# A change to a kernel

A Trainium2 kernel in raw Bass. Each change is traced through the code before it is run; then its result is given, and at the end why.

## The inputs

From the reference program:

~~~python
D_MODEL = 1024
BATCH = 1
SEQ = 1024
DEPTH = 1
GRID_W = 64
CTX_LEN = 256
H_A = 8
KV_A = 2
G_A = H_A // KV_A
DH_A = 64
WINDOW = 128
BLOCK = 128
BAND = BLOCK + 2 * WINDOW
H_B = 8
NOPE_B = 64
ROPE_B = 32
V_B = 64
Q_RANK = 384
KV_RANK = 256
MLA_SCALE = (NOPE_B + ROPE_B) ** -0.5
W_QA = H_A * DH_A
W_KA = KV_A * DH_A
W_VA = KV_A * DH_A
IN_WIDTHS = (W_QA, W_KA, W_VA, Q_RANK, KV_RANK, ROPE_B)
IN_DIM = sum(IN_WIDTHS)
SPLIT_POINTS = tuple(int(v) for v in np.cumsum(IN_WIDTHS)[:-1])
MIX_DIM = H_A * DH_A + H_B * V_B
N_EXPERTS = 16
CAP_FACTOR = 2
D_FF = 512
ROPE_BASE = 10000.0
EPS = 1e-6
CHUNK = 64
GDN_HEADS = 4
GDN_DK = 128
GDN_DV = 128
GDN_CONV = 4
ATT_HEADS = 8
ATT_DH = 64
ATT_BAND = 9
REL_CLIP = 128
D_FF_2 = 2816
FFN_CONV = 3
KEY_A = GDN_HEADS * GDN_DK
VAL_A = GDN_HEADS * GDN_DV
WIDTH_B = ATT_HEADS * ATT_DH
IN_SIZES = (KEY_A, KEY_A, VAL_A, VAL_A, GDN_HEADS, GDN_HEADS,
            WIDTH_B, WIDTH_B, WIDTH_B, D_MODEL, D_MODEL)
D_IN = sum(IN_SIZES)
def setup_inputs(seed=0):
    out = dict(first_inputs(seed))
    for name, value in second_inputs(seed + 1).items():
        if name != "x":
            out[name + "_2"] = value
    return out
def setup_inputs(seed=0):
    import zlib
    import numpy as np
    out = dict(_drawn_inputs(seed))
    spreads = {}
    factors = {'ctx': 2.696,
     'b_mod': 6.66,
     'norm_attn': 8.0,
     'norm_ffn': 6.896,
     'sink': 8.0,
     'q_norm': 8.0,
     'kv_norm': 8.0,
     'w_q_up': 2.856,
     'norm_mix_w_2': 4.714,
     'gdn_norm_w_2': 7.558,
     'norm_ffn_w_2': 13.36,
     'conv_ffn_b_2': 14.256,
     'norm_final_w_2': 7.48,
     'rel_bias_2': 3.419}
    for name, (base, spread) in spreads.items():
        noise = np.random.default_rng([zlib.crc32(name.encode()), seed]).standard_normal(out[name].shape)
        drawn = base * np.exp(spread * noise) if base else spread * noise
        out[name] = __import__('jax').numpy.asarray(drawn.astype(out[name].dtype))
    for name, factor in factors.items():
        out[name] = (out[name] * factor).astype(out[name].dtype)
    return out
~~~

## The kernel

This version passes the check below. Parts that the changes do not touch are left out, as marked.

~~~python
import numpy as np
import concourse.bass as bass
from concourse import mybir
F32 = mybir.dt.float32
BF16 = mybir.dt.bfloat16
U32 = mybir.dt.uint32
I32 = mybir.dt.int32
ALU = mybir.AluOpType
ACT = mybir.ActivationFunctionType
AX = mybir.AxisListType
P = 128
D = 1024
KD = D // P
SEQ, CTX = 1024, 256
NT, NC = SEQ // P, CTX // P
NK = NT + NC
BANK = 512
EPS = 1e-6
NEG = -1e30
HA, GA_, DA = 8, 4, 64
HB, NOPE, ROPE, VB_ = 8, 64, 32, 64
QKB = NOPE + ROPE
QR, KVR = 384, 256
# ... lines 24 to 26 left out
NE, CAP, FF = 16, 128, 512
KF = FF // P
GH, GDK = 4, 128
CHUNK = 64
HS, DS = 8, 64
LEAD = 512
# ... lines 33 to 36 left out
        self.eng, self.sem, self.n = eng, sem, 0
    def put(self, ins):
        ins.then_inc(self.sem, 1)
        self.n += 1
# ... lines 41 to 52 left out
    def sem(self, name):
        self.mine.append(self.nc.alloc_semaphore(name))
        return self.mine[-1]
    def kept_sem(self, name):
        return self.nc.alloc_semaphore(name)
# ... lines 58 to 61 left out
    def area(self, name, at, *shape, dtype=F32, parts=P):
        n = int(np.prod(shape)) * (2 if dtype == BF16 else 4) // 4
        assert at + n <= self.words, (name, at, n, self.words)
        return self.nc.alloc_sbuf_tensor_at(name, [parts, *shape], dtype, offset=self.base + 4 * at)
    def bank(self, b, n=BANK):
        return self.ps[:, BANK * b:BANK * b + n]
# ... lines 68 to 82 left out
        def _(act):
            for i in range(0, len(groups), 2):
                pieces, target, scale, shift = groups[i]
                act.wait_ge(tp, i + 1)
                src = c.ps[0:target.shape[0], BANK * (i % 8):BANK * (i % 8) + P * len(pieces)]
                nc.scalar.activation(target, src, ACT.Identity, scale=1.0 if scale is None else scale,
                                     bias=0.0 if shift is None else shift).then_inc(by_act, 1)
# ... lines 90 to 104 left out
        last = nc.tensor.matmul(out[32 * (q % 4):32 * (q % 4) + 32, :], silu[:, q, :], w[:, q, :], start=q < 4, stop=q >= 4, skip_group_check=True)
# ... lines 106 to 109 left out
    cleared, silu, sums, copied, columns, link, scales = (c.sem(f"mod_{s}") for s in ("cleared", "silu", "sums", "copied", "columns", "link", "scales"))
    squared, rooted, inverted, normed, turned, by_act, by_dve = (
        c.sem(f"rows_{s}") for s in ("squared", "rooted", "inverted", "normed", "turned", "by_act", "by_dve"))
# ... lines 113 to 195 left out
    mm, vec, copied, sq, scaled, sd, rs, link, turn = (c.sem(f"in_{s}") for s in
                                                       ("product", "rotated", "copied", "squares", "scaled", "root", "recip", "banks", "link"))
    squared, rooted, inverted, normed, turned, by_act, by_dve = (
        c.sem(f"late_rows_{s}") for s in ("squared", "rooted", "inverted", "normed", "turned", "by_act", "by_dve"))
# ... lines 200 to 210 left out
    def factors(i):
        t0, n, q = groups[i]
        return (k.scale_a if t0 < NT else k.scale_ac)[:, q:q + 1], k.mod[:, q, t0 // NT:t0 // NT + 1]
# ... lines 214 to 318 left out
            def turned_out(slot):
                i = 2 * slot + 1
                dve.wait_ge(turned, i + 1)
                scale, shift = factors(i)
                nc.vector.tensor_scalar(target(i), bank_of(i), scale, shift, ALU.mult, ALU.add).then_inc(by_dve, 1)
# ... lines 324 to 363 left out
            def turned_out(slot):
                i = 2 * slot
                act.wait_ge(turned, i + 1)
                scale, shift = factors(i)
                nc.scalar.activation(target(i), bank_of(i), ACT.Identity, scale=scale, bias=shift).then_inc(by_act, 1)
# ... lines 369 to 403 left out
    mm, act_done, vec, kr, link = (c.sem(f"up{which}_{s}") for s in ("product", "copied", "rotated", "shared", "link"))
# ... lines 405 to 458 left out
            def _(pool):
                src = k.kr_key[:, :, :].unsqueeze(2).to_broadcast([P, NK, HB, ROPE])
                for t in range(n):
                    nc.gpsimd.tensor_copy(k.b_tok[:, t, :, NOPE:QKB], src[:, t]).then_inc(kr, 1)
                pool.wait_ge(kr, n)
# ... lines 464 to 466 left out
        self.masks, self.sink, self.bias = masks, sink, bias
        self.tiles = len(values[0])
def attend_pairs(c, k, name, pairs, bufs, bias_in=None, before=None):
    nc = c.nc
    scored, apart, negmax, exped, sunk, inverted, evened, turned, out_act, out_dve, mixed, taken, link = (
        c.sem(f"{name}_{s}") for s in ("scored", "apart", "negmax", "exped", "sunk", "inverted", "evened", "turned", "out_act", "out_dve",
                                       "mixed", "taken", "link"))
# ... lines 474 to 476 left out
    pieces, of_pair, by = [], [], [0, 0]
# ... lines 478 to 488 left out
        at = SET * BANK * (u % 2) + e * second(u) + a
        return c.ps[:, at:at + m]
    def both(u):
        at = SET * BANK * (u % 2)
# ... lines 493 to 506 left out
        at = BANK * (TURN + use_of_piece[g] % 2)
# ... lines 508 to 511 left out
    with nc.Block(no_gpsimd_drain=True) as block:
# ... lines 513 to 577 left out
        def _(dve):
# ... lines 579 to 586 left out
            for s in range(-2, n + 1):
                u = s + 2
                if u < n:
# ... lines 590 to 597 left out
                    else:
# ... lines 599 to 603 left out
                        for e in range(2):
                            step.put(nc.vector.tensor_tensor_reduce(out=pre[:, u % 2, e, 0:m], in0=scores(u, e, 0, m), in1=pair.bias[e],
                                                                    scale=1.0, scalar=NEG, op0=ALU.add, op1=ALU.max,
                                                                    accum_out=st[:, 0, e:e + 1]))
# ... lines 608 to 620 left out
        def _(pool):
            for s, pair in enumerate(pairs):
                m = P * pair.tiles
                pool.wait_ge(inverted, s + 1)
                for e in range(2):
                    nc.gpsimd.tensor_tensor(prob[:, s % 3, e, 0:m], prob[:, s % 3, e, 0:m], col[:, s % 4, 0, e:e + 1].to_broadcast([P, m]),
                                            ALU.mult).then_inc(evened, 1)
        @block.scalar
        def _(act):
            for s in range(-2, n):
# ... lines 631 to 633 left out
                if u < n:
                    pair, st = pairs[u], col[:, u % 4]
                    act.wait_ge(negmax, u + 1)
                    if pair.sink is not None:
                        nc.scalar.activation(st[:, 4, :], st[:, 3, :], ACT.Exp).then_inc(sunk, 1)
                    if u >= 3:
                        act.wait_ge(turned, of_pair[u - 3][-1] + 1)
                    m = P * pair.tiles
# ... lines 642 to 648 stand in the diff
    prob, probT, col = bufs
    n, W, HALF = 2 * len(heads), NK * P, NK // 2
# ... lines 651 to 654 left out
        at = W * (u % 2)
# ... lines 656 to 662 left out
        at = BANK * (TURN + (3 * u + i) % 2)
        return c.ps[:, at:at + P * PART[i][1]]
    def turned_out(eng, u, i):
        if i == 1:
            eng.wait_ge(out_dve, u + 1)
        else:
            eng.wait_ge(out_act, 2 * u + (1 if i == 0 else 2))
    def place(u, i):
# ... lines 671 to 678 stand in the diff
                g = 3 * u + i
                if g >= 2:
                    turned_out(pe, (g - 2) // 3, (g - 2) % 3)
# ... lines 682 to 686 left out
            def mix(p, half):
# ... lines 688 to 694 left out
                for j in range(HALF * half, HALF * half + HALF):
                    for e in range(2):
                        last = nc.tensor.matmul(out[64 * e:64 * e + 64, :], heads[p].values[e][j],
                                                probT[:, p % 2, e, P * j:P * j + P], start=j == 0, stop=j == NK - 1,
                                                skip_group_check=True)
                if half == 1:
                    last.then_inc(mixed, 1)
# ... lines 702 to 749 left out
        def _(act):
            for s in range(-2, n):
# ... lines 752 to 757 left out
                if u < n:
# ... lines 759 to 762 left out
                    nc.scalar.activation(prob[:, u % 3, :], scores(u), ACT.Exp, bias=st[:, 0, u % 2:u % 2 + 1],
                                         accum_out=st[:, 1, u % 2:u % 2 + 1]).then_inc(exped, 1)
# ... lines 765 to 767 left out
def first_attention(c, k, d, upto=99):
    nc = c.nc
    g = lambda t: list(range(t, t + 4))
    F = k.F
# ... lines 772 to 775 left out
    k.junk = k.tmp
    k.w_in_in = [c.sem(f"w_in_in{i}") for i in range(3)]
    k.w_out_in = [c.kept_sem(f"w_out_in{i}") for i in range(2)]
    k.late_in = c.sem("late_constants_in")
    k.tile_in = [c.kept_sem(f"tile_in{t}") for t in range(NK)]
# ... lines 781 to 810 left out
    k.OT = c.area("OT", F + 38832, KD, SEQ)
    bufs = (c.area("prob", F + 30464, 3, 2, 5 * P), c.area("probT", F + 34304, 2, 10 * P), c.area("softmax_columns", F + 36864, 4, 5, 2), None)
# ... lines 813 to 816 left out
    for j in range(4):
        for qt in range(NT):
# ... lines 819 to 834 left out
            pairs.append(Pair([k.qT_a[64 * e:64 * e + 64, j, P * qt:P * qt + P] for e in range(2)], keys,
                              [[k.v_a[:, t, 64 * e:64 * e + 64] for t in tiles] for e in range(2)],
                              k.OT[:, j, P * qt:P * qt + P], masks,
# ... lines 838 to 844 stand in the diff
    transpose_groups(c, "turn_qb", groups, k.ident)
    k.v_b = c.area("v_b", F + 14400, NK, 512)
    project_up(c, k, d, "kv")
    k.kT_b = c.area("kT_b", F + 19520, HB, NK * P, parts=QKB)
    groups = [([k.b_tok[:, t, h, :] for t in ts], k.kT_b[:, h, P * ts[0]:P * ts[0] + P * len(ts)], None, None)
              for ts in ([0, 1, 2, 3], [4, 5, 6, 7], [8, 9]) for h in range(HB)]
    transpose_groups(c, "turn_kb", groups, k.ident)
    bufs = (c.area("prob_b", F + 5440, 3, NK * P), c.area("probT_b", F + 9280, 2, 2, NK * P), c.area("softmax_columns_b", F, 4, 3, 2))
# ... lines 853 to 867 stand in the diff
    x1, xn, h2T, junk, stat = k.x1, k.xn, k.h2T, k.junk, k.stat
    aff, affT, vals, idxs, idxf, rev, cols, sel = k.route
    wg, wu, wd = k.expert_w
# ... lines 871 to 876 stand in the diff
        @block.sync
# ... lines 878 to 897 stand in the diff
            sp.dma_start(wd[1][:, :, :], d["w_down"][1]).then_inc(k.wd_in[1], 16)
            sp.wait_ge(slab_summed, 2)
            sp.wait_ge(y_out, 16 * NT)
            sp.dma_start(wg[2][:, :, :], d["w_gate"][2]).then_inc(k.wg_in[2], 16)
            sp.dma_start(wu[2][:, :, :], d["w_up"][2]).then_inc(k.wg_in[2], 16)
# ... lines 903 to 916 stand in the diff
                if t:
                    pe.wait_ge(h_by_act, t)
                    pe.wait_ge(h_by_dve, t)
                for q in range(KD):
                    last = nc.tensor.transpose(c.ps[:, 4 * BANK + P * q:4 * BANK + P * q + P], xn[:, t % 4, P * q:P * q + P], k.ident[:, :])
                last.then_inc(turned, 1)
            def rate(t):
                pe.wait_ge(h_by_act, t + 1)
                pe.wait_ge(h_by_dve, t + 1)
# ... lines 926 to 929 left out
                for q in range(KD):
                    last = nc.tensor.matmul(rated_rows(t)[32 * (q % 4):32 * (q % 4) + 32, :], k.w_router[:, q, :], h2T[:, t % 2, q, :],
                                            start=q < 4, stop=q >= 4, skip_group_check=True)
                last.then_inc(rated, 1)
            def pick(t):
# ... lines 935 to 954 stand in the diff
            last.then_inc(lists, 1)
# ... lines 956 to 962 stand in the diff
                nc.tensor.matmul(c.bank(2 + i), k.ident[:, :], k.gate_f[:, BANK * i:BANK * i + BANK], start=True, stop=False)
                nc.tensor.matmul(c.bank(2 + i), k.pick_all[:, :], k.gate_part[i][:, :], start=False, stop=True).then_inc(gate_made, 1)
            pe.wait_ge(ranked, 1)
            for i, (at, src) in enumerate(((0, vals), (0, idxf), (32, rev[0]), (32, rev[1]))):
# ... lines 967 to 969 left out
        def _(act):
            def turned_out(t):
                act.wait_ge(turned, t + 1)
                if t >= 2:
                    act.wait_ge(rated, t - 1)
                for q in range(4):
                    last = nc.scalar.activation(h2T[:, t % 2, q, :], c.ps[:, 4 * BANK + P * q:4 * BANK + P * q + P], ACT.Identity,
                                                scale=k.scale_f[:, q:q + 1], bias=k.mod[:, 16 + q, 0:1])
                last.then_inc(h_by_act, 1)
            def exponents(b):
                act.wait_ge(shifted, b + 1)
                a = aff[:, :, 32 * b:32 * b + NE]
                nc.scalar.activation(a, a, ACT.Exp).then_inc(exped, 1)
            def routed_out(t):
                act.wait_ge(rated, t + 1)
# ... lines 985 to 1006 stand in the diff
                act.wait_ge(slab_summed, i + 1)
                nc.scalar.activation(k.gate_part[i][:, :], c.bank(i), ACT.Identity).then_inc(slab_out, 1)
            for i in range(2):
                act.wait_ge(gate_made, i + 1)
                nc.scalar.activation(k.gate_f[:, BANK * i:BANK * i + BANK], c.bank(2 + i), ACT.Identity).then_inc(gate_out, 1)
# ... lines 1012 to 1029 stand in the diff
                    dve.wait_ge(rated, t - 1)
                for q in range(4, 8):
                    last = nc.vector.tensor_scalar(h2T[:, t % 2, q, :], c.ps[:, 4 * BANK + P * q:4 * BANK + P * q + P], k.scale_f[:, q:q + 1],
                                                   k.mod[:, 16 + q, 0:1], ALU.mult, ALU.add)
                last.then_inc(h_by_dve, 1)
            def normed_tile(t):
                dve.wait_ge(rooted, t + 1)
                nc.vector.reciprocal(stat[:, 2, t:t + 1], stat[:, 1, t:t + 1]).then_inc(inverted, 1)
                dve.wait_ge(inverted, t + 1)
# ... lines 1039 to 1041 left out
                nc.vector.tensor_scalar(xn[:, t % 4, :], x1[:, t, :], stat[:, 2, t:t + 1], None, ALU.mult).then_inc(normed, 1)
            def soften(b, part):
                a, s = aff[:, :, 32 * b:32 * b + NE], cols[:, :, 4 * b:4 * b + 4]
                wide = lambda x: x.unsqueeze(2).to_broadcast([P, 4, NE])
                if part == 0:
                    dve.wait_ge(logits, 4 * b + 4)
# ... lines 1048 to 1052 left out
                else:
                    dve.wait_ge(exped, b + 1)
                    step(nc.vector.reduce_sum(s[:, 1, :], a, AX.X))
# ... lines 1056 to 1084 stand in the diff
            step(nc.vector.tensor_copy(idxf[0:NE, :], idxs[0:NE, :]))
            dve.sem_inc(ranked, 1)
            dve.wait_ge(listed, 4)
# ... lines 1088 to 1095 left out
def experts(c, k, d):
# ... lines 1097 to 1101 left out
    wg, wu, wd = k.expert_w
    with nc.Block(no_gpsimd_drain=True) as block:
        @block.sync
        def _(sp):
            sp.dma_start(k.norm_rows[:, :], d["norm_final"]).then_inc(k.norm_rows_in, 16)
            for e in range(3, NE):
                sp.wait_ge(s["hidden"], e - 2)
                sp.dma_start(wg[e % 3][:, :, :], d["w_gate"][e]).then_inc(k.wg_in[e % 3], 16)
# ... lines 1110 to 1221 left out
                nc.vector.tensor_tensor(h[:, :], c.bank(3), act_out[:, :], ALU.mult).then_inc(s["gated"], 1)
# ... lines 1223 to 1227 left out
def join_blocks(c, k, d, loads, x, xw, junk, stat, hT, w_z, w_ba, ring, ring_in, ba_rows, z, w_v, T, T3):
    nc = c.nc
    squared, weighed, weighed_sq, rooted, inverted, scaled, passed, rooted2, inverted2, normed, turned, by_act, by_dve = (
        c.sem(f"join_{s}") for s in ("squared", "weighed", "weighed_squared", "rooted", "inverted", "scaled", "passed", "rooted2", "inverted2",
                                     "normed", "turned", "by_act", "by_dve"))
    x_out, mix_in = [c.sem(f"x2_out{i}") for i in range(NT)], c.sem("norm_mix_in")
    rows_summed, ba_made, ba_out, ba_picked = c.sem("z_rows_summed"), c.sem("ba_made"), c.sem("ba_out"), c.sem("ba_picked")
    product, copied, gated, stored = (c.sem(f"z_{s}") for s in ("product", "copied", "weighed", "stored"))
    B11, B12, B21, B22 = (hT[:, 4 * a:4 * a + 4, BANK * b:BANK * b + BANK] for a in range(2) for b in range(2))
    with nc.Block(no_gpsimd_drain=True) as block:
# ... lines 1238 to 1262 left out
            def roots(t):
                act.wait_ge(squared, t + 1)
                nc.scalar.activation(stat[:, 1, t:t + 1], stat[:, 0, t:t + 1], ACT.Sqrt, bias=k.eps[:, 0:1]).then_inc(rooted, 1)
# ... lines 1266 to 1268 left out
            def turned_out(t):
                act.wait_ge(turned, t + 1)
                for q in range(4):
                    last = nc.scalar.activation(hT[:, q, P * t:P * t + P], turned_at(t, q), ACT.Identity, scale=k.norm_mix[:, q:q + 1])
                last.then_inc(by_act, 1)
# ... lines 1274 to 1319 left out
            def turned_out(t):
                dve.wait_ge(turned, t + 1)
                if t == 0:
                    dve.wait_ge(mix_in, 16)
                for q in range(4, KD):
                    last = nc.vector.tensor_scalar(hT[:, q, P * t:P * t + P], turned_at(t, q), k.norm_mix[:, q:q + 1], None, ALU.mult)
                last.then_inc(by_dve, 1)
# ... lines 1327 to 1354 left out
        def _(pe):
            def turn(t):
# ... lines 1357 to 1396 left out
def first_experts(c, k, d):
    nc, F = c.nc, k.F
    k.x1 = c.area("x1", F + 9216, NT, D)
    k.xn = c.area("xn", F + 17408, 4, D)
    k.h2T = c.area("h2T", F + 21504, 2, KD, P)
    at = F + 23552
    k.route = (c.area("aff", at, 4, 32 + NE), c.area("affT", at + 192, BANK, parts=32 + NE), c.area("top_vals", at + 704, CAP, parts=32 + NE),
               c.area("top_idx", at + 832, CAP, dtype=U32, parts=32 + NE), c.area("top_idx_f", at + 960, CAP, parts=32 + NE),
               [c.area(f"turned_back{i}", at + 1088 + 128 * i, CAP, parts=32 + NE) for i in range(2)], c.area("route_cols", at + 1344, 3, NT),
               c.area("pairs", at + 1368, 6, NE))
    k.w_router, k.rated, k.pick16 = c.area("w_router", at + 1464, KD, 32), c.area("rated_rows", at + 1720, 2, P), c.area("pick16", at + 1976, NE)
# ... lines 1408 to 1413 stand in the diff
    k.y_dram = nc.dram_tensor("expert_sums", (SEQ, D), F32).ap()
    k.norm_rows_in = c.kept_sem("norm_rows_in")
    k.wg_in, k.wd_in = [c.sem(f"wg_in{i}") for i in range(3)], [c.sem(f"wd_in{i}") for i in range(3)]
# ... lines 1417 to 1425 left out
    k.w_z, k.w_z_in = c.area("w_z", F + 5680, KD, 512), c.kept_sem("w_z_in")
# ... lines 1427 to 1434 left out
class Filler:
# ... lines 1436 to 1438 left out
        self.product, self.copied = c.sem("side_product"), c.sem("side_copied")
# ... lines 1440 to 1443 left out
        at = max(self.points.values(), default=0)
# ... lines 1445 to 1447 left out
    def multiply(self, pe, key):
        nc = self.c.nc
        while self.n < self.points[key]:
            f, half, q = self.n // 16, self.n // 8 % 2, self.n % 8
# ... lines 1452 to 1462 left out
    def copy_out(self, act, key):
        nc = self.c.nc
        while 8 * (self.out + 1) <= self.points[key]:
            u = self.out
            f, half = u // 2, u % 2
# ... lines 1468 to 1483 left out
def delta_features(c, k, d, hT, w, w_in, qv, kT, v_tile, acc, u, sq, T, T3, S, part, rows, w_v):
    nc = c.nc
    rows_out, picked = c.sem("feat_rows_out"), c.sem("feat_picked")
    made, w_summed, first_out, corner_out, combined, tapped, conv, ready, squared, summed = (
        c.sem(f"feat_{s}") for s in ("product", "w_summed", "first_out", "corner_out", "combined", "tapped", "convolved", "ready", "squared",
                                     "summed"))
    K, N, H = 4, 6, BANK
    B11, B21, B22 = (hT[:, 4 * a:4 * a + 4, H * b:H * b + H] for a, b in ((0, 0), (1, 0), (1, 1)))
    T1, T2, T4 = (T[:, i, :, :] for i in range(3))
    BANK_OF = {1: 0, 6: 1, 7: 2, 2: 0, 5: 3, 3: 4, 4: 5}
    FREED = (None, 1, 2, 4, 5, 6)
    ORDER = (1, 6, 7, 2, 5, 3, 4)
# ... lines 1496 to 1503 left out
        flat, at = qv[:, :, :, :, :].rearrange("p h t r n -> p (h t r n)"), 2 * P * (NT * h + t0) - CHUNK
        last = 2 * P * (NT * h + NT - 1) + CHUNK
# ... lines 1506 to 1512 left out
    def factors(f, m):
        return {1: (block_of(f, 0, 0), B11), 2: (block_of(f, 0, 1), B21), 3: (sum_of(f, 2), B22), 4: (block_of(f, 1, 1), T4),
                5: (sum_of(f, 0), T1), 6: (sum_of(f, 1), T2), 7: (block_of(f, 1, 0), T3[:, :, :])}[m]
# ... lines 1516 to 1518 left out
        at = (2 * f + g) * K + K - 1 - j
# ... lines 1520 to 1522 left out
        def _(sp):
            for f in range(2, N):
                sp.wait_ge(made, 7 * (f - 1))
                sp.dma_start(w[f % 2][:, :, :], d["w_feat"][f]).then_inc(w_in[f % 2], 16)
# ... lines 1527 to 1650 left out
def delta_tokens(c, k, d, hT, w_v, v, qv, kT, v_tile, kd, kbg, vb, rows, fill):
    nc = c.nc
    rows_link = c.sem("first_rows_link")
    linear, exped, logged, gated, sums, exponents, scaled = (c.sem(f"gates_{s}") for s in ("linear", "exp", "log", "gate", "sums", "exponents",
                                                                                          "scaled"))
    copied, turned, used, stored, link = (c.sem(f"tokens_{s}") for s in ("copied", "turned", "used", "stored", "link"))
    product = k.v_made
    G = k.gates
    T = NT * GH
# ... lines 1660 to 1665 left out
        def _(sp):
            for f in range(2):
                fill.load_weights(sp, f)
            for t in range(NT):
                sp.wait_ge(copied, t + 1)
                sp.dma_start(k.v_dram[t], v[:, t, :]).then_inc(stored, 16)
            sp.wait_ge(stored, 16 * NT)
# ... lines 1673 to 1700 left out
        def _(pool):
            step = Chain(pool, rows_link)
            pool.wait_ge(exponents, 1)
            decay_rows(nc, k, step, *rows, 0)
            decay_rows(nc, k, step, *rows, 1)
# ... lines 1706 to 1772 left out
    spread, made, exps, exps_q, paired, at, placed, masked, one, base, t1, t1_out, z, sub, fin, uv_out, wt_out, link = (
        c.sem(f"inv_{s}") for s in ("spread", "made", "decay", "decay_q", "paired", "rows", "placed", "masked", "first", "base", "t1", "t1_out",
                                    "z", "sub", "final", "uv_out", "wt_out", "link"))
# ... lines 1776 to 1778 left out
    def bank(t, b, n=W):
        return c.bank(3 * (t % 2) + b, n)
# ... lines 1781 to 1796 left out
        def _(sp):
            for r in range(2):
                sp.dma_start(k.gates[C * r:C * r + C, G_IN, :], k.gates[C - C * r:2 * C - C * r, G_Q, :]).then_inc(gates_turned, 16)
            for f in range(5):
                fill.load_weights(sp, f + 2)
                fill.store(sp, f)
# ... lines 1803 to 1941 left out
def delta_scan(c, k, qv, kd, PT, UV, S, Sg, Us, o, tq, z, fill, gates_turned):
    nc = c.nc
    wq, us, ku, st, sg, ot, link = (c.sem(f"scan_{s}") for s in ("wq", "u", "ku", "state", "decayed", "out", "link"))
    N = SEQ // CHUNK
# ... lines 1946 to 1948 left out
        def _(sp):
            for t in range(NT):
                for r in range(2):
                    sp.dma_start(z[CHUNK * r:CHUNK * r + CHUNK, t], k.z_dram[t, CHUNK - CHUNK * r:2 * CHUNK - CHUNK * r]).then_inc(k.z_in, 16)
            fill.load_weights(sp, 7)
            fill.store(sp, 5)
# ... lines 1955 to 1975 left out
        def _(act):
            fill.copy_out(act, ("scan", N - 1))
# ... lines 1978 to 2005 left out
def gated_norm(c, k, o, z, tmp, cols, oaT, loads, fill):
    nc = c.nc
    sums, rooted, link, made, turned, out = (c.sem(f"gnorm_{s}") for s in ("sums", "root", "link", "made", "turned", "out"))
    T = NT * GH
# ... lines 2010 to 2012 left out
        def _(sp):
            for i in range(2):
                sp.wait_ge(fill.stored[i], 16 * 3)
            for f in range(6):
                sp.dma_start(fill.qkT[:, f, :], k.qk_dram[f]).then_inc(fill.loaded, 16)
            for dst, src, s in loads:
                sp.dma_start(dst, src).then_inc(s, 16)
# ... lines 2020 to 2057 left out
def mix_branches(c, k, d, hT, aT, bT, big, small, S, T, Ta, Tb, part, pr, sig, w_o, x, slot, xn, norm_row, stat, junk, hT3, ffn_w, WT, copies):
    nc = c.nc
    G, N = 8, 16
    s_in = [c.sem(f"branch_s_in{i}") for i in range(2)]
    made, rows_summed, w_summed, first_out, corner_out, combined, opened, scaled, mixed = (
        c.sem(f"branch_{s}") for s in ("product", "rows_summed", "w_summed", "first_out", "corner_out", "combined", "opened", "scaled", "mixed"))
    w_o_in, row_in = [c.sem(f"w_out_2_in{i}") for i in range(2)], c.sem("norm_row_in")
    w_o_summed, t_summed, made_o, copied_o, added = (c.sem(f"out_{s}") for s in ("w_summed", "t_summed", "product", "copied", "added"))
    squared, rooted, inverted, normed, turned, by_act, by_dve, stored = (
        c.sem(f"x3_{s}") for s in ("squared", "rooted", "inverted", "normed", "turned", "by_act", "by_dve", "stored"))
    H = BANK
    BANK_OF = {1: 0, 6: 1, 7: 2, 2: 0, 5: 3, 3: 4, 4: 5}
    FREED = (None, 1, 2, 4, 5, 6)
    ORDER = (1, 6, 7, 2, 5, 3, 4)
# ... lines 2072 to 2077 left out
    def row_sums(g):
        return [(T if g < G else Ta if g < 12 else Tb)[:, i, :, :] for i in range(3)]
# ... lines 2080 to 2095 left out
    def factors(g, m):
        B11, B12, B21, B22 = blocks(g)
        T1, T2, T4 = row_sums(g)
        return {1: (block_of(g, 0, 0), B11), 2: (block_of(g, 0, 1), B21), 3: (sum_of(g, 2), B22), 4: (block_of(g, 1, 1), T4),
                5: (sum_of(g, 0), T1), 6: (sum_of(g, 1), T2), 7: (block_of(g, 1, 0), B12)}[m]
    def ready(g, m):
        return 7 * g + ORDER.index(m) + 1
    PAIRS, USED = NT // 2, 10
# ... lines 2104 to 2263 left out
            def turned_out(n):
                t = TILES[n]
                act.wait_ge(turned, n + 1)
                nc.scalar.activation(hT3[:, 0:4, P * t:P * t + P], c.bank(4).rearrange("p (q n) -> p q n", q=4), ACT.Identity).then_inc(by_act, 1)
# ... lines 2268 to 2320 left out
            def add(g, f):
                at = 2 * (g - 12) + f
                dve.wait_ge(scaled, 2 * (g - G) + f + 1)
                nc.vector.tensor_tensor(sig[:, at, :], sig[:, at, :], sig[:, 8 + at, :], ALU.add).then_inc(mixed, 1)
# ... lines 2325 to 2335 left out
            def turned_out(n):
                t = TILES[n]
                dve.wait_ge(turned, n + 1)
                nc.vector.tensor_copy(hT3[:, 4:8, P * t:P * t + P], c.bank(5).rearrange("p (q n) -> p q n", q=4)).then_inc(by_dve, 1)
# ... lines 2340 to 2421 left out
def ffn_up(c, k, d, hT, raw, L1, L2, X2, act, acc, u, corners, T, part, chain, down):
    nc = c.nc
    NP, H, Q, ENDING, SUMMED, RING = NF2 // 2, BANK, BANK // 2, 4, 6, 8
# ... lines 2425 to 2445 left out
    def added(p, m, n):
        return COMBINED * p + ADDED_AT[m] + n
# ... lines 2448 to 2937 left out
    def put(name, *shape, dtype=F32):
        n = int(np.prod(shape)) * (2 if dtype == BF16 else 4) // 4
        t = c.area("s_" + name, at[0], *shape, dtype=dtype)
        at[0] += -(-n // 8) * 8
        return t
# ... lines 2943 to 3009 left out
        def _(pe):
            pe.wait_ge(fill.loaded, 16 * 6)
            pe.wait_ge(h_in[0], 16 * NT)
# ... lines 3013 to 3113 left out
    def put(name, *shape, dtype=F32, parts=P):
        n = int(np.prod(shape)) * (2 if dtype == BF16 else 4) // 4
        t = c.area(name, at[0], *shape, dtype=dtype, parts=parts)
        at[0] += -(-n // 8) * 8
        return t
# ... lines 3119 to 3226 left out
~~~

## The check

Each version is built for the chip and then run in the instruction-level simulator with its race detector on. The run must end, and the outputs must be finite and agree with the reference within bounds. A version can fail by a data race, a semaphore race, a deadlock, NaN or inf, wrong values, a read of memory that it has not written, or a refusal by the build. The simulator fills memory that was never written with NaN and refuses most reads of bytes that still belong to an earlier tile. The race detector takes semaphore waits and drains, with what follows from them, as order. Queue order serves between TensorE's matmuls and transposes, except in the row-tile case below; on another engine it does not order a compute instruction's write after an earlier compute instruction's read, whatever the distance. It also counts as data races, when nothing orders them, two engines on one PSUM bank and 32-partition quadrant, reads included; two matmuls from different row tiles of one tiling mode into one bank and quadrant; and two Pool instructions in which different Q7 cores both read or both write the same 16 partitions, the cores being counted from each operand's start partition. A wait on an engine's compute instruction covers its earlier compute instructions. Most reads of SBUF or PSUM bytes last written under another tensor's name are refused, padding included.

## Change 1, to the kernel above

~~~diff
--- before.py
+++ after.py
@@ -642,7 +642,7 @@
                     for e in range(2):
                         nc.scalar.activation(prob[:, u % 3, e, 0:m], scores(u, e, 0, m) if pre is None else pre[:, u % 2, e, 0:m],
                                              ACT.Exp, bias=st[:, 1, e:e + 1], accum_out=st[:, 2, e:e + 1]).then_inc(exped, 1)
-def attend_latent(c, k, name, heads, bufs, before=None):
+def attend_latent(c, k, name, heads, bufs, d):
     nc = c.nc
     scored, negmax, exped, evened, turned, out_act, out_dve, mixed, taken, link = (
         c.sem(f"{name}_{s}") for s in ("scored", "negmax", "exped", "evened", "turned", "out_act", "out_dve", "mixed", "taken", "link"))
@@ -671,8 +671,19 @@
         a, m = PART[i]
         return probT[:, (u // 2) % 2, u % 2, P * a:P * (a + m)]
     with nc.Block(no_gpsimd_drain=True) as block:
-        if before is not None:
-            block.sync(before)
+        @block.sync
+        def _(sp):
+            sp.dma_start(k.w_out[0], d["w_out"][0]).then_inc(k.w_out_in[0], 16)
+            sp.wait_ge(mixed, n // 4)
+            sp.dma_start(k.w_out[1], d["w_out"][1]).then_inc(k.w_out_in[1], 16)
+        @block.gpsimd
+        def _(pool):
+            for half in range(2):
+                pool.wait_ge(k.w_out_in[half], 16)
+                row = k.gate_a[:, BANK * half:BANK * half + BANK].unsqueeze(1).to_broadcast([P, 2, BANK])
+                for q in range(0, KD, 2):
+                    w = k.w_out[half][:, q:q + 2, :]
+                    nc.gpsimd.tensor_tensor(w, w, row, ALU.mult).then_inc(k.w_out_gated, 1)
         @block.tensor
         def _(pe):
             def turn(u, i):
@@ -838,7 +849,8 @@
                               k.sink[:, :].rearrange("p (e j) -> p j e", e=2)[:, j, :]))
     attend_pairs(c, k, "window", pairs, bufs, before=up_weights)
     k.b_tok = c.area("b_tok", F + 6720, NK, HB, QKB)
-    k.qT_b = c.area("qT_b", F + 30464, HB, SEQ, parts=QKB)
+    qT_and_w = c.area("qT_b_and_w_out", F + 30464, HB, SEQ)
+    k.qT_b = qT_and_w[0:QKB, :, :]
     project_up(c, k, d, "q")
     groups = [([k.b_tok[:, t, h, :] for t in g(t0)], k.qT_b[:, h, P * t0:P * t0 + BANK], QKB ** -0.5, None)
               for t0 in (0, 4) for h in range(HB)]
@@ -853,15 +865,15 @@
     heads = [Pair([k.qT_b[:, 2 * i + e, P * qt:P * qt + P] for e in range(2)], [k.kT_b[:, 2 * i + e, :] for e in range(2)],
                   [[k.v_b[:, t, 64 * (2 * i + e):64 * (2 * i + e) + 64] for t in range(NK)] for e in range(2)],
                   k.OT[:, 4 + i, P * qt:P * qt + P]) for i in range(HB // 2) for qt in range(NT)]
-    k.w_out = [c.area("w_out0", F + 1024, KD, BANK), c.area("w_out1", F + 5120, KD, BANK)]
-    def out_weights(sp):
-        sp.dma_start(k.w_out[0][:, :, :], d["w_out"][0]).then_inc(k.w_out_in[0], 16)
-    attend_latent(c, k, "latent", heads, bufs, before=out_weights)
+    k.w_out = [c.area("w_out0", F + 1024, KD, BANK)[:, :, :],
+               qT_and_w[:, 0:HB // 2, :].rearrange("p h n -> p (h n)").rearrange("p (q n) -> p q n", n=BANK)]
+    k.w_out_gated = c.kept_sem("w_out_gated")
+    attend_latent(c, k, "latent", heads, bufs, d)
 def mix_and_route(c, k, d):
     nc = c.nc
-    product, gated, summed, squared, rooted, inverted, normed, turned, h_by_act, h_by_dve, logits = (
-        c.sem(f"mix_{s}") for s in ("product", "gated", "summed", "squared", "rooted", "inverted", "normed", "turned", "h_by_act", "h_by_dve",
-                                    "logits"))
+    product, first_out, combined, w_summed, rows_summed, squared, rooted, inverted, normed, turned, h_by_act, h_by_dve, logits = (
+        c.sem(f"mix_{s}") for s in ("product", "first_out", "combined", "w_summed", "rows_summed", "squared", "rooted", "inverted", "normed",
+                                    "turned", "h_by_act", "h_by_dve", "logits"))
     shifted, exped, soft, lists, ranked, listed, link = (
         c.sem(f"route_{s}") for s in ("shifted", "exped", "soft", "lists", "ranked", "listed", "link"))
     xn_out, y_out, router_in = [c.sem(f"xn_out{i}") for i in range(4)], c.sem("x1_out"), c.sem("router_in")
@@ -871,6 +883,24 @@
     rated, rows_out = c.sem("route_rated"), c.sem("route_rows_out")
     slab_in, slab_summed, slab_out, gate_made, gate_out = (c.sem(f"gate_f_{s}") for s in ("slab_in", "summed", "copied", "made", "out"))
     NR = CAP // 8
+    NPAIR, ORDER, COMBINED = NT // 2, (1, 2, 6, 5, 3, 7, 4), 10
+    BANK_OF = {1: 0, 2: 0, 6: 1, 5: 2, 3: 3, 7: 1, 4: 3}
+    B11, B12, B21, B22 = (k.w_out[half][:, 4 * low:4 * low + 4, :] for low in range(2) for half in range(2))
+    T1, T2, T4 = k.mix_T12[:, 0], k.mix_T12[:, 1], k.mix_T4[:, :, :]
+    def rows_of(t, low):
+        return k.OT[:, 4 * low:4 * low + 4, P * t:P * t + P]
+    def row_sums(p, i):
+        return k.mix_S[:, p % 2, i]
+    def factors(p, m):
+        a, b = 2 * p, 2 * p + 1
+        return {1: (rows_of(a, 0), B11), 2: (rows_of(a, 1), B21), 3: (row_sums(p, 2), B22), 4: (rows_of(b, 1), T4),
+                5: (row_sums(p, 0), T1), 6: (row_sums(p, 1), T2), 7: (rows_of(b, 0), B12)}[m]
+    def made(p, m):
+        return 7 * p + ORDER.index(m) + 1
+    def added(p, n):
+        return COMBINED * p + n
+    def complete(t):
+        return added(t // 2, 5 if t % 2 == 0 else 10)
     def rated_rows(t):
         return c.bank(7 - t // 4)[:, BANK // 2 + P * (t % 2):BANK // 2 + P * (t % 2) + P]
     with nc.Block(no_gpsimd_drain=True) as block:
@@ -878,20 +908,23 @@
         def _(sp):
             for t in range(NT):
                 sp.dma_start(x1[:, t, :], d["x"][0, P * t:P * t + P, :]).then_inc(k.tile_in[t], 16)
-            sp.dma_start(k.w_out[1][:, :, :], d["w_out"][1]).then_inc(k.w_out_in[1], 16)
             sp.dma_start(k.w_router[:, :, :], d["w_router"]).then_inc(router_in, 16)
             sp.dma_start(k.pick16[:, :], d["pick16"]).then_inc(router_in, 16)
-            sp.dma_start(wg[0][:, :, :], d["w_gate"][0]).then_inc(k.wg_in[0], 16)
-            sp.dma_start(wu[0][:, :, :], d["w_up"][0]).then_inc(k.wg_in[0], 16)
-            sp.dma_start(wd[0][:, :, :], d["w_down"][0]).then_inc(k.wd_in[0], 16)
-            sp.wait_ge(product, NT)
-            sp.dma_start(k.gate_slab[0][:, :, :], d["w_mod"][10]).then_inc(slab_in, 16)
-            for t in range(NT):
+            def rows_out_of(t):
                 sp.wait_ge(normed, t + 1)
                 sp.dma_start(k.xn_dram[P * t:P * t + P, :], xn[:, t % 4, :]).then_inc(xn_out[t % 4], 16)
                 sp.dma_start(k.y_dram[P * t:P * t + P, :], x1[:, t, :]).then_inc(y_out, 16)
-            sp.wait_ge(product, 2 * NT)
-            sp.dma_start(k.gate_slab[1][:, :, :], d["w_mod"][11]).then_inc(slab_in, 16)
+            for t in range(NT - 2):
+                rows_out_of(t)
+            sp.wait_ge(product, 7 * NPAIR)
+            for i in range(2):
+                sp.dma_start(k.gate_slab[i][:, :, :], d["w_mod"][10 + i]).then_inc(slab_in, 16)
+            sp.wait_ge(combined, COMBINED * NPAIR)
+            sp.dma_start(wg[0][:, :, :], d["w_gate"][0]).then_inc(k.wg_in[0], 16)
+            for t in range(NT - 2, NT):
+                rows_out_of(t)
+            sp.dma_start(wu[0][:, :, :], d["w_up"][0]).then_inc(k.wg_in[0], 16)
+            sp.dma_start(wd[0][:, :, :], d["w_down"][0]).then_inc(k.wd_in[0], 16)
             sp.dma_start(wg[1][:, :, :], d["w_gate"][1]).then_inc(k.wg_in[1], 16)
             sp.dma_start(wu[1][:, :, :], d["w_up"][1]).then_inc(k.wg_in[1], 16)
             sp.wait_ge(slab_summed, 1)
@@ -903,14 +936,37 @@
             sp.dma_start(wd[2][:, :, :], d["w_down"][2]).then_inc(k.wd_in[2], 16)
             for i in range(4):
                 sp.wait_ge(xn_out[i], 16 * (NT // 4))
+        @block.gpsimd
+        def _(pool):
+            pool.wait_ge(k.w_out_gated, KD)
+            for p in range(NPAIR):
+                n, a, b = 4 * p, 2 * p, 2 * p + 1
+                if p >= 2:
+                    pool.wait_ge(product, 7 * (p - 1))
+                nc.gpsimd.tensor_tensor(row_sums(p, 0), rows_of(b, 0), rows_of(b, 1), ALU.add).then_inc(rows_summed, 1)
+                pool.wait_ge(rows_summed, n + 1)
+                nc.gpsimd.tensor_tensor(row_sums(p, 1), row_sums(p, 0), rows_of(a, 0), ALU.subtract).then_inc(rows_summed, 1)
+                nc.gpsimd.tensor_tensor(rows_of(b, 0), rows_of(a, 0), rows_of(b, 0), ALU.subtract).then_inc(rows_summed, 1)
+                pool.wait_ge(rows_summed, n + 2)
+                nc.gpsimd.tensor_tensor(row_sums(p, 2), rows_of(a, 1), row_sums(p, 1), ALU.subtract).then_inc(rows_summed, 1)
+            pool.wait_ge(rows_summed, 4 * NPAIR)
         @block.tensor
         def _(pe):
-            def mix(half, t):
-                i = NT * half + t
-                if i >= 4:
-                    pe.wait_ge(gated, i - 3)
-                for q in range(KD):
-                    last = nc.tensor.matmul(c.bank(i % 4), k.OT[:, q, P * t:P * t + P], k.w_out[half][:, q, :], start=q == 0, stop=q == KD - 1)
+            def mix(p, m):
+                if m == 2:
+                    pe.wait_ge(first_out, p + 1)
+                elif m in (7, 4):
+                    pe.wait_ge(combined, added(p, {7: 2, 4: 5}[m]))
+                elif p:
+                    pe.wait_ge(combined, added(p - 1, {1: 1, 6: 6, 5: 8, 3: 10}[m]))
+                if m in (5, 6, 7, 3):
+                    pe.wait_ge(rows_summed, 4 * p + {5: 1, 6: 2, 7: 3, 3: 4}[m])
+                if m in (5, 6, 7, 4):
+                    pe.wait_ge(w_summed, {5: 1, 6: 2, 7: 3, 4: 4}[m])
+                x, w = factors(p, m)
+                for q in range(4):
+                    last = nc.tensor.matmul(c.bank(BANK_OF[m]), x[:, q, :], w[:, q, :], start=q == 0 and m != 2, stop=q == 3,
+                                            skip_group_check=True)
                 last.then_inc(product, 1)
             def turn(t):
                 pe.wait_ge(normed, t + 1)
@@ -935,20 +991,35 @@
                 pe.wait_ge(rows_out, t + 1)
                 nc.tensor.matmul(c.bank(6 + t // 4)[:, NE * (t % 4):NE * (t % 4) + NE], k.rated[:, t % 2, :], k.pick16[:, :], start=True, stop=True,
                                  skip_group_check=True).then_inc(logits, 1)
-            pe.wait_ge(k.w_out_in[0], 16)
-            for t in range(NT):
-                mix(0, t)
-            pe.wait_ge(k.w_out_in[1], 16)
-            pe.wait_ge(router_in, 32)
-            for t in range(NT + 3):
-                if t < NT:
-                    mix(1, t)
-                if 0 <= t - 3 < NT:
-                    pick(t - 3)
-                if 0 <= t - 1 < NT:
-                    turn(t - 1)
-                if 0 <= t - 2 < NT:
-                    rate(t - 2)
+            pe.wait_ge(k.w_out_gated, KD)
+            for p in range(NPAIR):
+                mix(p, 1)
+                if p:
+                    turn(2 * p - 2)
+                mix(p, 2)
+                mix(p, 6)
+                if p:
+                    turn(2 * p - 1)
+                mix(p, 5)
+                if p == 1:
+                    pe.wait_ge(router_in, 32)
+                if p:
+                    rate(2 * p - 2)
+                mix(p, 3)
+                if p:
+                    pick(2 * p - 2)
+                mix(p, 7)
+                if p:
+                    rate(2 * p - 1)
+                mix(p, 4)
+                if p:
+                    pick(2 * p - 1)
+            turn(NT - 2)
+            turn(NT - 1)
+            rate(NT - 2)
+            pick(NT - 2)
+            rate(NT - 1)
+            pick(NT - 1)
             pe.wait_ge(soft, 2)
             for j in range(4):
                 last = nc.tensor.transpose(c.ps[0:32 + NE, 6 * BANK + P * j:6 * BANK + P * j + P], aff[:, j, :], k.ident[:, :])
@@ -956,7 +1027,7 @@
             for i in range(2):
                 pe.wait_ge(slab_in, 16 * (i + 1))
                 if i == 0:
-                    pe.wait_ge(summed, 2 * NT)
+                    pe.wait_ge(combined, COMBINED * NPAIR)
                 mod_sums(nc, c.bank(i), k.silu_c, k.gate_slab[i]).then_inc(slab_summed, 1)
             for i in range(2):
                 pe.wait_ge(slab_out, i + 1)
@@ -985,22 +1056,30 @@
                 if t >= 2:
                     act.wait_ge(logits, t - 1)
                 nc.scalar.activation(k.rated[:, t % 2, :], rated_rows(t), ACT.Identity).then_inc(rows_out, 1)
-            for t in range(NT + 1):
+            def roots(t):
+                act.wait_ge(combined, complete(t))
                 if t:
-                    turned_out(t - 1)
-                if t >= 2:
-                    routed_out(t - 2)
-                if t < NT:
-                    act.wait_ge(summed, NT + t + 1)
-                    if t:
-                        act.wait_ge(squared, t)
-                    nc.scalar.activation(junk[:, :], x1[:, t, :], ACT.Square, scale=D ** -0.5, accum_out=stat[:, 0, t:t + 1]).then_inc(squared, 1)
-                    act.wait_ge(squared, t + 1)
-                    nc.scalar.activation(stat[:, 1, t:t + 1], stat[:, 0, t:t + 1], ACT.Sqrt, bias=k.eps[:, 0:1]).then_inc(rooted, 1)
-                if t == 6:
-                    exponents(0)
-                if t == 7:
-                    nc.scalar.activation(cols[:, 2, 0:1], k.eps[:, 0:1], ACT.Exp)
+                    act.wait_ge(squared, t)
+                nc.scalar.activation(junk[:, :], x1[:, t, :], ACT.Square, scale=D ** -0.5, accum_out=stat[:, 0, t:t + 1]).then_inc(squared, 1)
+                act.wait_ge(squared, t + 1)
+                nc.scalar.activation(stat[:, 1, t:t + 1], stat[:, 0, t:t + 1], ACT.Sqrt, bias=k.eps[:, 0:1]).then_inc(rooted, 1)
+            for p in range(NPAIR):
+                act.wait_ge(product, made(p, 1))
+                if p >= 2:
+                    act.wait_ge(combined, added(p - 2, 9))
+                nc.scalar.activation(k.mix_part[:, p % 2, :], c.bank(0), ACT.Identity).then_inc(first_out, 1)
+                if p:
+                    turned_out(2 * p - 2)
+                    turned_out(2 * p - 1)
+                    routed_out(2 * p - 2)
+                roots(2 * p)
+                if p:
+                    routed_out(2 * p - 1)
+                roots(2 * p + 1)
+            turned_out(NT - 2)
+            exponents(0)
+            turned_out(NT - 1)
+            routed_out(NT - 2)
             routed_out(NT - 1)
             exponents(1)
             for i in range(2):
@@ -1012,18 +1091,9 @@
         @block.vector
         def _(dve):
             step = Chain(dve, link)
-            def mixed(half, t):
-                i = NT * half + t
-                at = slice(BANK * half, BANK * half + BANK)
-                tmp = k.tmp[:, BANK * (i % 2):BANK * (i % 2) + BANK]
-                if half == 0:
-                    dve.wait_ge(k.tile_in[t], 16 * 2)
-                dve.wait_ge(product, i + 1)
-                if i >= 2:
-                    dve.wait_ge(summed, i - 1)
-                nc.vector.tensor_tensor(tmp, c.bank(i % 4), k.gate_a[:, at], ALU.mult).then_inc(gated, 1)
-                dve.wait_ge(gated, i + 1)
-                nc.vector.tensor_tensor(x1[:, t, at], tmp, x1[:, t, at], ALU.add).then_inc(summed, 1)
+            def add(out, x, y, op, after):
+                dve.wait_ge(combined, after)
+                nc.vector.tensor_tensor(out, x, y, op).then_inc(combined, 1)
             def turned_out(t):
                 dve.wait_ge(turned, t + 1)
                 if t >= 2:
@@ -1056,29 +1126,56 @@
                     step(nc.vector.reciprocal(s[:, 1, :], s[:, 1, :]))
                     nc.vector.tensor_tensor(a, a, wide(s[:, 1, :]), ALU.mult).then_inc(soft, 1)
             step(nc.vector.memset(aff[:, :, :], 0.0))
-            for t in range(NT):
-                mixed(0, t)
-            for t in range(NT + 1):
-                if t < NT:
-                    mixed(1, t)
-                if t:
-                    turned_out(t - 1)
-                if t < NT:
-                    normed_tile(t)
-                if t == 6:
+            dve.wait_ge(k.w_out_gated, KD)
+            nc.vector.tensor_tensor(T1, B12, B11, ALU.subtract).then_inc(w_summed, 1)
+            dve.wait_ge(w_summed, 1)
+            nc.vector.tensor_tensor(T2, B22, T1, ALU.subtract).then_inc(w_summed, 1)
+            nc.vector.tensor_tensor(B12, B22, B12, ALU.subtract).then_inc(w_summed, 1)
+            dve.wait_ge(w_summed, 2)
+            nc.vector.tensor_tensor(T4, T2, B21, ALU.subtract).then_inc(w_summed, 1)
+            low, high = slice(0, BANK), slice(BANK, D)
+            for p in range(NPAIR):
+                a, b, part = x1[:, 2 * p, :], x1[:, 2 * p + 1, :], k.mix_part[:, p % 2, :]
+                if p:
+                    turned_out(2 * p - 2)
+                dve.wait_ge(k.tile_in[2 * p], 16 * 2)
+                dve.wait_ge(product, made(p, 2))
+                nc.vector.tensor_tensor(a[:, low], a[:, low], c.bank(0), ALU.add).then_inc(combined, 1)
+                dve.wait_ge(first_out, p + 1)
+                dve.wait_ge(product, made(p, 6))
+                nc.vector.tensor_tensor(part, part, c.bank(1), ALU.add).then_inc(combined, 1)
+                if p:
+                    turned_out(2 * p - 1)
+                add(a[:, high], a[:, high], part, ALU.add, added(p, 2))
+                dve.wait_ge(product, made(p, 5))
+                add(a[:, high], a[:, high], c.bank(2), ALU.add, added(p, 3))
+                if p == NPAIR - 1:
                     soften(0, 0)
-                if t == 7:
-                    soften(0, 1)
+                dve.wait_ge(product, made(p, 3))
+                add(a[:, high], a[:, high], c.bank(3), ALU.add, added(p, 4))
+                dve.wait_ge(product, made(p, 7))
+                add(part, part, c.bank(1), ALU.add, added(p, 3))
+                normed_tile(2 * p)
+                dve.wait_ge(k.tile_in[2 * p + 1], 16 * 2)
+                add(b[:, high], b[:, high], part, ALU.add, added(p, 6))
+                add(b[:, high], b[:, high], c.bank(2), ALU.add, added(p, 7))
+                add(b[:, low], b[:, low], part, ALU.add, added(p, 6))
+                dve.wait_ge(product, made(p, 4))
+                add(b[:, low], b[:, low], c.bank(3), ALU.subtract, added(p, 9))
+                if p == NPAIR - 1:
+                    turned_out(NT - 2)
+                normed_tile(2 * p + 1)
+            turned_out(NT - 1)
+            soften(0, 1)
             soften(1, 0)
             soften(1, 1)
             dve.wait_ge(lists, 1)
-            step(nc.vector.tensor_copy(affT[:, :], c.bank(6)[0:32 + NE, :]))
             for r in range(NR):
-                top = vals[:, 8 * r:8 * r + 8]
-                step(nc.vector.max(top, affT[:, :]))
-                step.put(nc.vector.max_index(idxs[:, 8 * r:8 * r + 8], top, affT[:, :]))
+                top, left = vals[:, 8 * r:8 * r + 8], affT[:, :] if r else c.bank(6)[0:32 + NE, :]
+                step(nc.vector.max(top, left))
+                step.put(nc.vector.max_index(idxs[:, 8 * r:8 * r + 8], top, left))
                 if r < NR - 1:
-                    step(nc.vector.match_replace(affT[:, :], top, affT[:, :], -1.0))
+                    step(nc.vector.match_replace(affT[:, :], top, left, -1.0))
             step.wait()
             step.put(nc.vector.tensor_copy(rev[0][32:32 + NE, :], vals[32:32 + NE, ::-1]))
             step.put(nc.vector.tensor_copy(rev[1][32:32 + NE, :], idxs[32:32 + NE, ::-1]))
@@ -1408,6 +1505,8 @@
     k.junk = c.area("route_junk", k.rope_at, D)
     k.gate_slab, k.gate_part = [c.area(f"gate_slab{i}", F + a, KD, BANK) for i, a in enumerate((1024, 5120))], [c.area("gate_part0", k.silu_rows_at + 392, BANK),
                                                                                                          c.area("gate_part1", k.rope_at + D, BANK)]
+    k.mix_T12, k.mix_T4 = c.area("w_out_sums", F + 5120, 2, 4, BANK), c.area("w_out_sums4", F + 25600, 4, BANK)
+    k.mix_S, k.mix_part = c.area("OT_sums", F + 34560, 2, 3, 4, P), c.area("mix_part", F + 27648, 2, BANK)
     k.valT = c.area("valT", F + 37888, NE)
     k.idxT = c.area("idxT", F + 37904, NE, dtype=U32)
     k.xn_dram = nc.dram_tensor("xn_rows", (SEQ, D), F32).ap()
~~~

### Trace

1. Hunks in order.
   - Latent attention: the SP loads both `w_out` halves. Pool multiplies them by `gate_a` and raises `w_out_gated`.
   - `qT_b` becomes partitions 0:96 of `qT_b_and_w_out`, and half 1 of `w_out` uses the same tensor.
   - Mix phase: seven products per pair of row tiles, in banks 0 to 3. New semaphores are `first_out`, `combined`, `w_summed` and `rows_summed`.
   - SP order: the `xn`/`y` rows are split around the slabs and `wg[0]`.
   - Pool gains the row sums. The PE, ACT and DVE loops are rewritten.
   - Top-k reads bank 6 directly in round 0.
   - New areas are `mix_T12`, `mix_T4`, `mix_S` and `mix_part`.

2. Does the load of `w_out[1]` land on live queries? `heads` has 32 pairs, `i` outer and `qt` inner, so n = 64 and the wait is `mixed` >= 16. `mixed` rises once per pair, at half 1. At 16, pairs 0 to 15 are mixed, and these are i = 0, 1, which use heads 0 to 3. The half covers `[:, 0:HB // 2, :]`, which is heads 0 to 3. Pair 16 reads heads 4 and 5, at F+34560 and up. TensorE matmuls complete in order, so the scores of pairs 0 to 15 are finished. This place is ordered.

3. Names and shapes. The view merges 4 x 1024 contiguous words and splits them into 8 x 512, the shape of `w_out0`. Writer and reader share one tensor name. `w_out0` is F+1024 to 5120, clear of `prob_b` at F+5440.

4. Gating. `KD // 2` = 4 instructions for each of 2 halves give 8 increments, and every reader waits `w_out_gated` >= KD = 8. Each instruction follows `w_out_in[half]` >= 16. The semaphore is a `kept_sem`. Scaling the output columns by the gate before the product equals gating afterwards. The operands are SBUF with a stride-0 broadcast, legal on Pool. Whether the unprinted lines hold another Pool body in this block cannot be seen.

5. Space in the mix phase.
   - `mix_T12`: F+5120 to 9216, and x1 begins at 9216.
   - `mix_T4`: F+25600 to 27648. `pick16` ends at 23552+1992 = 25544.
   - `mix_part`: 27648 to 28672.
   - `w_out[1]`: 30464 to 34560.
   - `mix_S`: 34560 + 3072 = 37632, below `valT` at 37888.
   - The expert weight addresses are not printed. All their loads now follow `combined` >= 40, which comes after every product and sum. The slabs wait `product` >= 28; they cover `w_out0` and T1/T2, whose DVE reads are behind `w_summed` 4, awaited by the PE for m = 4.

6. Algebra. A11 = a low, A12 = a high, A21 = b low, A22 = b high. Pool makes S1 = A21+A22, S2 = S1-A11, A11-A21 in place, and S4 = A12-S2. DVE makes T1 = B12-B11, T2 = B22-T1, B22-B12 in place, and T4 = T2-B21. DVE then sums C11 = M1+M2, C12 = M1+M6+M5+M3, C22 = M1+M6+M7+M5 and C21 = M1+M6+M7-M4. The last uses `ALU.subtract` with out = b low. This is the Winograd form, signs included.

7. Is the in-place write of A21 ordered after its read by S1? `rows_summed` n+1 lies between. S4 waits n+2, which covers S2. Pair 2 waits `product` >= 7, so all products of pair 0 have read its `mix_S` slot. Pool's own reads of that slot are covered by the n+2 of pair 0 and the n+1 of pair 2. All operands start at partition 0, so each Q7 core keeps its own partitions. On DVE the overwrite of B12 follows `w_summed` 1, which ended T1's read, and T4 waits 2.

8. PSUM banks, pair p. DVE steps: 1 reads bank 0, 2 bank 1 (M6), 4 bank 2, 5 bank 3 (M3), 6 bank 1 (M7), 8 bank 2, 10 bank 3 (M4). The PE waits 1, 6, 8, 10 of the previous pair before products 1, 6, 5, 3, and 2 and 5 of its own pair before 7 and 4. Each equals the last reader of that bank. ACT reads bank 0 after made(p,1), and product 2 waits `first_out` p+1, so the ACT and DVE reads are separated too. Product 2 has start False on bits that product 1 set in bank 0; nothing clears that bank between, since `turn` writes banks 4 and 5.

9. `part` and x1. ACT refills `mix_part` slot p%2 after added(p-2,9), the last read. Step 6 overwrites `part` after added(p,3), which read it. Step 7 waits 6, 8 waits 7, 9 waits 6, 10 waits 9. `roots(2p)` waits step 5, the last write of tile a, and `roots(2p+1)` waits step 10. `tile_in` >= 32 precedes each tile's first add.

10. Cycle check, p = 1.
    - PE: mix 1, turn(0) (normed 1, already produced), mix 2, mix 6, turn(1), mix 5, rate(0), mix 3, pick(0), mix 7, rate(1), mix 4, pick(1).
    - ACT: first_out, turned_out(0), turned_out(1), routed_out(0), roots(2), routed_out(1), roots(3). pick(0) needs rows_out 1, which precedes roots(2). roots(2) needs combined 15, hence mix 3, issued before pick(0).
    - DVE: turned_out(0), steps 1 and 2, turned_out(1), steps 3 to 6, normed_tile(2). Step 6 needs mix 7, after pick(0), and that is satisfied.
    - pick(1) needs routed_out(1), after roots(2), also satisfied. Pair 2 repeats this.

11. rate(4) writes bank 6, where logits 0 to 3 lie; its write and the read by `soften(0, 0)` must be ordered. The guard, if any, is within unprinted lines. If it waits for the softening, does that close a circle? As far as printed, `soften(0, 0)` needs logits 4 (pick(3), pair 2), turned_out(5) and mix(3,5), all issued before rate(4), so these close no circle. DVE turned_out(6) needs normed 7, produced earlier. turn(7) needs normed 8 and h_by_act 7; ACT reaches turned_out(6) after roots(7), which needs combined 40. This terminates. `exponents(0)` precedes `soften(0, 1)`.

12. SP: rows 0 to 5 are stored before the slab wait, so `xn` slots for tiles 4 to 7 are freed by rows 0 to 3. Rows 6 and 7 are stored after combined 40, and nothing on DVE needs them earlier. xn reuse against the PE is covered because turned_out(t-4) was waited before.

13. Rated rows: rate(1) follows pick(0), which waited rows_out 1, so ACT has left bank 7. `h2T` and `rated` double buffers keep their waits. The removed `cols[:, 2, 0:1]` Exp only warmed the table, as far as printed.

14. Top-k round 0: `max`, `max_index` and `match_replace` read bank 6 partitions 0:48. VectorE may read one PSUM tensor, and the PSUM page of the Trainium skill exempts the match-value pairs besides. `match_replace` fills all 48 rows of `affT` before round 1 reads them, after a `step`. `lists` precedes it; the later PE transposes wait `ranked`.

15. Numbers: fp32 Winograd adds a small rounding error before routing. A top-k boundary could flip, but one level of sums keeps this small.

16. Forecast: no printed line breaks. The riskiest new access is the `w_out[1]` load over query heads 0 to 3, closed by `sp.wait_ge(mixed, n // 4)`. Remaining doubt lies in the unprinted guard of rate(4), the unprinted Pool use and rounding at the routing boundary. A pass is expected.

Verdict before the run: it passes the check (chance of passing: 82 in 100).

### Result

The version failed with a semaphore race.

~~~text
SemaphoreRace: PE (I-7903) waits for semaphore $147 gate_f_slab_in >= 16, which can be met by SP (I-7481) (incremented it to 16) and also by SP (I-7482) (incremented it to 32): on hardware the wait may pass after either.
~~~

## Trying a fix

PE's wait is `pe.wait_ge(slab_in, 16 * (i + 1))` at i = 0. SP instructions I-7481 and I-7482 are the two `gate_slab` loads, each raising `gate_f_slab_in` by 16. The change put them in one loop behind `product` >= 28, with no wait between. A DMA's increments come from engines that finish separately, so part counts of both loads can make 16 while slab 0 is incomplete. Before, rows and `normed` waits stood between the loads; likely the unprinted `xn_out` wait behind `normed` supplied the order. The increment to 32 must follow either PE's wait or the full count of 16. Waiting for 16 on SP before the second load supplies the latter without another semaphore. `wg_in` and `router_in` also join loads, but PE waits for the whole 32 on `router_in`; the `wg_in` waits are unprinted and likely whole too.

~~~diff
--- before.py
+++ after.py
@@ -919,4 +919,6 @@
             sp.wait_ge(product, 7 * NPAIR)
             for i in range(2):
+                if i:
+                    sp.wait_ge(slab_in, 16)
                 sp.dma_start(k.gate_slab[i][:, :, :], d["w_mod"][10 + i]).then_inc(slab_in, 16)
             sp.wait_ge(combined, COMBINED * NPAIR)
~~~

The load of slab 1 is issued only after slab 0 has given all 16 increments, so only the first load can meet PE's wait for 16, and 32 still means both. The first load needs nothing issued after the new wait, so no circle forms. Counts and space are unchanged. The remaining risk is a second fault hidden by this message, in the guard of `rate`, the expert weight addresses or the rounding before routing. A pass is likelier. Chance of passing: 82 in 100.

The patched version passed the check.

The run confirms that ordering the second slab load after `slab_in` >= 16 removes the race; it was not run on a chip. The patch cures the fault. It gives up the overlap of the two slab loads, and SP also holds back `wg[0]` and the last row stores until slab 0 has landed. The `xn_out` wait and whole-count `wg_in` waits that the try names are guesses at left-out lines, marked as likely there. No other printed place needs mending.

## Why change 1 failed

An increment that a wait did not count is safe when it is ordered after the wait, or after the increments that the wait counted; the second slab load had neither order. Before, the row stores and the waits on `normed` lay between the loads. They likely gave the order, with a wait for those stores in the left-out lines of `normed_tile`; the printed lines do not show it.

A chip could be harmed. The Trainium skill's page on DMA states that the SDMA engines finish independently, that a shared semaphore's count can be filled by the later DMA's early completions, and that stale data was seen on trn2. `mod_sums` could then read part of slab 0 before it arrives. No run shows wrong values here; on a chip it is not run.

The trace in hindsight. Step 5 reached the place and checked the memory under the slabs: "The slabs wait `product` >= 28; they cover `w_out0` and T1/T2". Step 12 mentioned "the slab wait" and went on to the `xn` slots. Neither set `.then_inc(slab_in, 16)` in a loop of two against `pe.wait_ge(slab_in, 16 * (i + 1))`. That the count identified the slab was assumed.

The removed lines showed the change. Before, slab 0 was issued after `sp.wait_ge(product, NT)` and slab 1 after `sp.wait_ge(product, 2 * NT)`, with row stores and the waits on `normed` between them. Those waits are not on `slab_in`, so the order that they likely gave to the two increments was easy to miss when they went.

Step 12's account of the PE guard holds: DVE runs `turned_out(t - 4)`, with its wait on `turned`, before `normed_tile(t)`. Step 16 then named the unprinted lines and rounding as the remaining doubts, and `slab_in` was not among them. Its forecast "no printed line breaks" is false: both slab loads and the wait that they race with are printed.

To carry over. When a change brings two DMA loads on one semaphore closer together, check that each wait below the total, or the full count it waits for, comes before the second load is issued; otherwise add such an order, as the patch does, or give each load in flight its own semaphore.
